# A change to a kernel

A Trainium2 kernel in raw Bass. Each change is traced through the code before it is run; then its result is given, and at the end why.

## The inputs

From the reference program:

~~~python
D_MODEL = 1024
BATCH = 1
SEQ = 256
DEPTH = 2
N_MIXERS = 2
GRID_W = 64
Q_BLOCK = 128
EPS = 1e-6
A_HEAD_DIM = 64
A_N_HEADS = D_MODEL // (2 * A_HEAD_DIM)
A_ROT = A_HEAD_DIM // 4
ROPE_THETA_1D = 500000.0
B_HEAD_DIM = 128
B_N_HEADS = D_MODEL // B_HEAD_DIM
B_N_KV = max(1, B_N_HEADS // 4)
B_GROUP = B_N_HEADS // B_N_KV
ROPE_THETA_AXIAL = 10000.0
D_FF = -(-8 * D_MODEL // (3 * 256)) * 256
N_A_LAYERS = (DEPTH + 1) // 2
N_B_LAYERS = DEPTH // 2
DEPTH_2 = 1
GMLP_WIDTH = 768
GMLP_GROUPS = 4
GMLP_GROUP_DIM = GMLP_WIDTH // GMLP_GROUPS
GMLP_CHUNK = 128
HEAD_DIM = 64
HEADS_PER_GROUP = 4
DILATED_GROUPS = ((128, 1), (512, 4), (2048, 16))
N_ATTN_GROUPS = 3
N_ATTN_HEADS = N_ATTN_GROUPS * HEADS_PER_GROUP
ATTN_WIDTH = N_ATTN_HEADS * HEAD_DIM
ATTN_OUT_WIDTH = HEADS_PER_GROUP * HEAD_DIM
ATTN_BLOCK = 128
ROPE_THETA = 500000.0
ROT_DIM = HEAD_DIM // 4
N_BRANCHES = 2
IN_WIDTH = 2 * GMLP_WIDTH + 3 * ATTN_WIDTH + N_BRANCHES * D_MODEL
D_FF_2 = 2816
def setup_inputs(seed=0):
    out = dict(first_inputs(seed))
    for name, value in second_inputs(seed + 1).items():
        if name != "x":
            out[name + "_2"] = value
    return out
def setup_inputs(seed=0):
    import zlib
    import numpy as np
    out = dict(_drawn_inputs(seed))
    spreads = {}
    factors = {'ada_b': 2.785,
     'norm1_g': 8.0,
     'norm2_g': 5.829,
     'a_lam_q1': 3.585,
     'a_lam_k1': 8.0,
     'a_lam_q2': 8.0,
     'a_subln_g': 8.0,
     'b_qnorm_g': 8.0,
     'b_knorm_g': 8.0,
     'mix_norm_g_2': 4.736,
     'gmlp_norm_g_2': 8.0,
     'ffn_norm_g_2': 10.926,
     'conv_b_2': 31.464,
     'final_norm_g_2': 8.064}
    for name, (base, spread) in spreads.items():
        noise = np.random.default_rng([zlib.crc32(name.encode()), seed]).standard_normal(out[name].shape)
        drawn = base * np.exp(spread * noise) if base else spread * noise
        out[name] = __import__('jax').numpy.asarray(drawn.astype(out[name].dtype))
    for name, factor in factors.items():
        out[name] = (out[name] * factor).astype(out[name].dtype)
    return out
~~~

## The kernel

This version passes the check below. Parts that the changes do not touch are left out, as marked.

~~~python
import math
from contextlib import ExitStack
import numpy as np
import concourse.bass as bass
from concourse import mybir
F32 = mybir.dt.float32
F32R = mybir.dt.float32r
I32 = mybir.dt.int32
ALU = mybir.AluOpType
ACT = mybir.ActivationFunctionType
AX = mybir.AxisListType
P = 128
D = 1024
S = 256
T = S // P
KD = D // P
# ... lines 17 to 19 left out
HC = CH // 2
# ... lines 21 to 28 left out
QKV_A, WO_A, IN_0, OUT_0, QKV_B, WO_B, IN_1, OUT_1 = 0, 24, 32, 76, 98, 110, 118, 162
IN_C, TAIL_C, BR_A, BR_B, OUT_C, UP_C, DOWN_C, END = 184, 228, 230, 236, 238, 246, 290, 312
RAW = 4
SPL = 6
# ... lines 33 to 35 left out
CHUNK_DONE_A = {7: 0, 9: 1, 11: 2, 15: 3, 19: 4, 23: 5}
BANKS_FREE_A = {12: 2, 20: 4}
ADA_SLOTS = 4
# ... lines 39 to 46 stand in the diff
    after.update(dict(zip(range(80, 88), (98, 99, 104, 105, 114, 115, 116, 117))))
# ... lines 48 to 65 stand in the diff
def pieces(o):
    return ((0, 4), (4, 8)) if o == 4 else ((0, 2), (2, 4), (4, 6), (6, 8))
def pieces_done(o, t, p):
    first = sum(2 * len(pieces(n)) for n in range(o))
# ... lines 70 to 81 left out
def first_steps(steps, n):
    return {step: index for step, index in steps.items() if index < n}
# ... lines 84 to 88 left out
def program(nc, x_in, c_in, ada_w, ada_b, norm1_g, norm2_g, a_w_qkv, a_w_o, lq1, lk1, lq2, lk2,
# ... lines 90 to 93 left out
    with ctx:
        def sem(name):
            return ctx.enter_context(nc.semaphore(name))
# ... lines 97 to 99 left out
        ada = sb("ada", [P, ADA_SLOTS, 2, CH])
# ... lines 101 to 106 left out
        ones = sb("ones", [P, P])
        vecs = sb("vecs", [P, 237])
        cond = sb("cond", [P, KD])
# ... lines 110 to 112 left out
        stat = sb("stat", [P, 188])
# ... lines 114 to 131 left out
        prob_a = at_u("prob_a", [P, 2, 2, T, S], 4096)
        rope_t = at_u("rope_t", [P, T, 32, 16], 4096)
        wgt = at_u("wgt", [P, 2, T, S], 6144)
        wgtT = at_u("wgtT", [P, 2, T, S], 7168)
        att = at_u("att", [P, T, D], 8192)
# ... lines 137 to 183 left out
        bank = [ctx.enter_context(nc.psum_tensor(f"bank{n}", [P, CH], F32)) for n in range(8)]
        N1_V, N2_V, MIX_V, FFN_V, SUB_V, BSP_V, CONV_V, ADAB_V = 0, 16, 32, 40, 48, 49, 53, 141
        SS, RSTD, MX, NMX, DEN, RDEN, MISC = 0, 20, 40, 72, 104, 136, 168
        MEAN, MEAN_Y, ROOT, ROOT_Y = 176, 180, 184, 186
        neg_lam = stat[:, MISC:MISC + 1]
        raw_in = [sem(f"raw_in{n}") for n in range(RAW)]
        early_in = [sem(f"early_in{n}") for n in range(EARLY)]
        ada_in = [sem(f"ada_in{n}") for n in range(ADA_SLOTS)]
        hi_done = sem("hi_done")
# ... lines 193 to 198 stand in the diff
        ada_col = sem("ada_col")
        c_load = sem("c_load")
# ... lines 201 to 233 left out
        sc_ok, nmx_ok, exp_ok, wgt_ok, wgt_t, wgt_ev, pv_ok, o_sq, o_ok = (
            sem(n) for n in ("sc_ok", "nmx_ok", "exp_ok", "wgt_ok", "wgt_t", "wgt_ev", "pv_ok", "o_sq", "o_ok"))
# ... lines 236 to 258 left out
        def ada_tile(a):
            n = a % ADA_SLOTS
            if ADA_SLOTS <= a < ADA_SLOTS + EARLY:
                return early[:, a - ADA_SLOTS], early_in[a - ADA_SLOTS], 16
            if a < 16:
                return ada[:, n], ada_in[n], 16 if a < ADA_SLOTS else 32
            return ada[:, n], ada_in[n], 16 * ((a - 16) // ADA_SLOTS + (2 if n < 2 else 3))
        block = ctx.enter_context(nc.Block())
        @block.sync
        def _(sp):
            def slot_free(m, turn=None):
                m = at(m, turn, LOOP)
                for a, q in sorted(LOAD_BEFORE.items()):
                    if q == m:
                        load_ada(a)
                if m >= RAW:
                    sp.wait_ge(lo_done, m - RAW + 1)
            def load_wide(m, w, u, c0, turn=None, n=CH, per=2 * CH):
                slot_free(m, turn)
                src = w.rearrange("(k p) n -> p k n", p=P)[:, 2 * u:2 * u + 2, cols(c0, turn, per, n)]
                sp.dma_start(raw[:, m % RAW], src).then_inc(raw_in[m % RAW], 32)
            def load_pair(m, w, u, c0, turn=None):
                slot_free(m, turn)
                v = w.rearrange("(k p) n -> p k n", p=P)
                for half in range(2):
                    src = v[:, 2 * u:2 * u + 2, cols(half * FF + c0, turn, CH, HC)]
                    sp.dma_start(raw[:, m % RAW, :, half * HC:(half + 1) * HC], src).then_inc(raw_in[m % RAW], 16)
            def load_tall(m, w, k):
                slot_free(m)
                sp.dma_start(raw[:, m % RAW], w[k * P:(k + 1) * P, :].rearrange("p (a n) -> p a n", a=2)).then_inc(
                    raw_in[m % RAW], 32)
            def load_ada(a):
                g, k = divmod(a, 8)
                layer, j = divmod(g, 6)
# ... lines 293 to 300 stand in the diff
                    src = ada_w[layer][k * P:(k + 1) * P, j * D:(j + 1) * D].rearrange("p (a n) -> p a n", a=2)
                sp.dma_start(tile, src).then_inc(arrived, 16)
            sp.dma_start(c_rows[:], c_in[0].rearrange("(k p) -> k p", p=P)).then_inc(c_load, 16)
            def load_a(m):
                c, u = TILES_A[m]
                load_wide(QKV_A + m, a_w_qkv[0], u, c * CH)
            for a in range(2):
                load_ada(a)
            for t in range(T):
                sp.dma_start(x[:, t], x_in[0, t * P:(t + 1) * P, :]).then_inc(x_load, 16)
# ... lines 311 to 359 left out
            for j in range(2):
                slot_free(TAIL_C + j)
                src = w_in_c[0].rearrange("(k p) n -> p k n", p=P)[:, 4 * j:4 * j + 4, 11 * CH:W2_COLS]
                sp.dma_start(raw[:, (TAIL_C + j) % RAW].rearrange("p a (b n) -> p (a b) n", b=2), src).then_inc(
# ... lines 364 to 377 left out
            for t in range(T):
                sp.wait_ge(out_d, t + 1)
                sp.dma_start(out[0, t * P:(t + 1) * P, HALF:D], xn[:, t, HALF:D]).then_inc(stored, 16)
            sp.wait_ge(stored, 32 * T)
        def acc_of(g):
            if g in (1, 8):
                return gate_row[:] if g == 1 else ada_late[:]
            if g in (2, 5):
# ... lines 386 to 391 stand in the diff
            power = [0]
            nc.gpsimd.memset(ident[:], 0.0).then_inc(const_ok, 1)
            nc.gpsimd.memset(ones[:], 1.0).then_inc(const_ok, 1)
# ... lines 395 to 398 left out
            def bias_row(g):
                layer, j = divmod(g, 6)
                n = GATES.index(g)
                if n:
                    pool.wait_ge(bias_in, 16 * n)
                nc.gpsimd.memset(acc_of(g), 0.0).then_inc(bias_zero, 1)
                pool.wait_ge(bias_zero, n + 1)
                pool.dma_start(acc_of(g)[0:1], ada_b[layer:layer + 1, j * D:(j + 1) * D]).then_inc(bias_in, 16)
            bias_row(2)
            def inv_sqrt(first, n, width):
                nc.gpsimd.tensor_scalar(stat[:, RSTD + first:RSTD + first + n], stat[:, SS + first:SS + first + n],
                                        1.0 / width, EPS, ALU.mult, ALU.add).then_inc(pre_tmp, 1)
# ... lines 411 to 419 left out
            def root(r, with_y=False):
# ... lines 421 to 424 left out
                for t in range(T):
                    mean, after, mean_y, after_y, first, second = (stat[:, c:c + 1] for c in (
                        MEAN + 2 * t, MEAN + 2 * t + 1, MEAN_Y + 2 * t, MEAN_Y + 2 * t + 1, ROOT + t, ROOT_Y + t))
                    if with_y:
                        pool.wait_ge(part_sx, 2 * t + 2)
                        step(nc.gpsimd.tensor_scalar(first, mean, after, EPS, ALU.add, ALU.add))
                        step(nc.gpsimd.tensor_scalar(second, first, EPS, mean_y, ALU.mult, ALU.add))
                        pool.wait_ge(part_sq, 4 * r + 2 * t + 2)
                        step(nc.gpsimd.tensor_scalar(second, second, after_y, None, ALU.add))
                        nc.gpsimd.tensor_tensor(second, second, half[:, 0:1], ALU.pow).then_inc(root_ok, 1)
                        nc.gpsimd.tensor_tensor(first, first, half[:, 0:1], ALU.pow).then_inc(root_x, 1)
                    else:
                        pool.wait_ge(part_sq, 4 * r + 2 * t + 2)
                        step(nc.gpsimd.tensor_scalar(first, mean, after, EPS, ALU.add, ALU.add))
                        nc.gpsimd.tensor_tensor(first, first, half[:, 0:1], ALU.pow).then_inc(root_ok, 1)
            norm(0)
            pool.wait_ge(ada_done, 8)
# ... lines 442 to 451 left out
            pool.wait_ge(ada_done, 12)
# ... lines 453 to 459 left out
            for h in range(8):
# ... lines 461 to 465 left out
                nc.gpsimd.tensor_tensor(factor, factor, stat[:, RDEN + 4 * h:RDEN + 4 * h + 2], ALU.mult).then_inc(qk_r, 1)
# ... lines 467 to 492 left out
            pool.wait_ge(ada_red, COLUMN[9] + 1)
# ... lines 494 to 508 left out
        def _(act):
            def split(m, turn=None):
                if m >= END:
                    return
                m = at(m, turn, LOOP)
                act.wait_ge(raw_in[m % RAW], 32 * (m // RAW + 1))
                if m >= SPL:
                    act.wait_ge(mm_done, m - SPL + 1)
                nc.scalar.activation(w_hi[:, m % SPL], raw[:, m % RAW], ACT.Copy).then_inc(hi_done, 1)
# ... lines 518 to 602 left out
            nc.scalar.activation(stat[:, MISC + 7:MISC + 8], ones[:, 0:1], ACT.Silu)
            act.wait_ge(setup_t, 1)
            nc.scalar.activation(cond[:], bank[5][:, 0:KD], ACT.Silu).then_inc(setup, 1)
# ... lines 606 to 630 left out
            split(0)
            high_0(0)
            high_0(1)
            for m in range(1, SPL + AHEAD):
                split(m)
            high_0(2)
            high_0(3)
            def exp_a(i):
                act.wait_ge(nmx_ok, i + 1)
                for c in range(2):
                    for t in range(T):
                        n = 4 * i + 2 * c + t
                        last = nc.scalar.activation(
                            prob_a[:, i % 2, c, t], bank[SCORE_BANKS_A[i] + c][:, t * S:(t + 1) * S], ACT.Exp,
                            bias=stat[:, NMX + n:NMX + n + 1], scale=0.125, accum_out=stat[:, DEN + n:DEN + n + 1])
                last.then_inc(exp_ok, 1)
# ... lines 647 to 651 left out
            for m in range(24):
# ... lines 653 to 658 left out
                    take_chunk_a(CHUNK_DONE_A[m + LEAD_EV])
                if m == 22:
# ... lines 661 to 667 stand in the diff
                    nc.scalar.activation(w_spT[:], bank[7][:].rearrange("p (g t) -> p g t", g=4), ACT.Copy).then_inc(setup, 1)
                if m == 9:
                    act.wait_ge(setup_v, 1)
                    nc.scalar.activation(stat[:, MISC + 4:MISC + 6], stat[:, MISC + 2:MISC + 4], ACT.Exp).then_inc(setup, 1)
            def high_a(p):
                act.wait_ge(t_done, 4 * TURNED[1] + p + 1)
                nc.scalar.activation(h_hi[:, 2 * p:2 * p + 2], bank[PAIR_BANKS_A[p]][:].rearrange("p (k s) -> p k s", k=2),
# ... lines 675 to 696 stand in the diff
            for m in range(WO_A, IN_0 - SKEW):
                split(m + SPL)
# ... lines 699 to 712 left out
            def feed_forward(base, f, gate_n):
                for j in range(4):
                    split(base + SPL + j)
                silu(base, f, 0, 0)
                for turn in range(5):
                    for j in range(LOOP):
                        if j % 4 == 3:
                            u_high(f, j // 4, j // 4, turn)
                        split(base + 4 + SPL + j, turn)
# ... lines 722 to 725 left out
                for k in range(KF - SKEW):
                    if k == 3:
                        u_high(f, NCH_FF - 1, 0)
                    split(base + 4 * NCH_FF + SPL + k)
# ... lines 730 to 750 left out
            def exp_b(i):
                act.wait_ge(nmx_ok, 8 + i + 1)
                if i >= 2:
                    act.wait_ge(wgt_t, 8 + i - 1)
                for t in range(T):
                    n = 2 * i + t
                    last = nc.scalar.activation(prob_b[:, i % 2, t], bank[4 + i % 3][:, t * S:(t + 1) * S], ACT.Exp,
                                                bias=stat[:, NMX + n:NMX + n + 1], scale=stat[:, RDEN + n:RDEN + n + 1],
                                                accum_out=stat[:, DEN + n:DEN + n + 1])
                last.then_inc(exp_ok, 1)
            def take_probs(i):
                act.wait_ge(wgt_t, 8 + i + 1)
# ... lines 763 to 916 left out
            for j in range(4):
                split(UP_C + SPL + j)
            take_first()
            for c in range(NCH_FF - 1):
                for j in range(4):
                    split(UP_C + 4 * c + 4 + SPL + j)
# ... lines 923 to 926 left out
            for k in range(KF):
                if k == 2:
                    gelu(NCH_FF - 1, 0)
                split(DOWN_C + SPL + k)
# ... lines 931 to 946 left out
        def _(v_):
            ve = nc.vector
            chain = [0]
            def link(ins):
                chain[0] += 1
                ins.then_inc(dve, 1)
                v_.wait_ge(dve, chain[0])
            def low(m, turn=None):
# ... lines 955 to 960 left out
                if m in TAKE_AFTER:
                    take_vector(TAKE_AFTER[m])
                for a, q in FOLD_AFTER.items():
                    if q == m:
                        fold(a)
            def fold(a):
                g, k = divmod(a, 8)
                tile, arrived, count = ada_tile(a)
                acc, w = acc_of(g), tile.rearrange("p a n -> p (a n)")
                v_.wait_ge(arrived, count)
                if k == 0:
# ... lines 972 to 978 stand in the diff
                                                op1=ALU.add).then_inc(ada_done, 1)
# ... lines 980 to 986 stand in the diff
                    else:
                        link(last)
                        link(ve.transpose(w, acc))
                        v_.wait_ge(ada_red, COLUMN[g])
                        ve.tensor_reduce(block_sums[:], w.rearrange("p (b r) -> p b r", r=32), AX.X, ALU.add).then_inc(ada_done, 1)
            def take_vector(g):
                v_.wait_ge(ada_red, COLUMN[g] + 1)
                if g in BY_BLOCKS:
                    for b in range(4):
                        lanes = slice(32 * b, 32 * b + 32)
                        last = ve.tensor_tensor(mod[lanes, 8 * g:8 * g + 8],
                                                bank[6][lanes, 0:32].rearrange("p (q b) -> p b q", b=4)[:, b],
                                                vecs[lanes, ADAB_V + 8 * g:ADAB_V + 8 * g + 8], ALU.add)
                    last.then_inc(ada_col, 1)
                    return
                ve.tensor_tensor(mod[:, 8 * g:8 * g + 8], sums_of(g), vecs[:, ADAB_V + 8 * g:ADAB_V + 8 * g + 8],
                                 ALU.add).then_inc(ada_col, 1)
            def make_gains(first, g):
                v_.wait_ge(ada_col, COLUMN[g] + 1)
                ve.scalar_tensor_tensor(out=gains[:], in0=mod[:, 8 * g:8 * g + 8], scalar=1.0,
                                        in1=vecs[:, first:first + KD], op0=ALU.add, op1=ALU.mult).then_inc(gain_ok, 1)
            def operand(v, gain=None, shift=None, column=None, then=None):
                def affine(kk):
                    v_.wait_ge(t_done, 4 * TURNED[v] + kk + 1)
                    for k in (2 * kk, 2 * kk + 1):
                        last = ve.tensor_scalar(hf[:, k], bank[4 + kk][:, k % 2 * S:(k % 2 + 1) * S], gain[:, k:k + 1],
                                                0.0 if shift is None else shift[:, k:k + 1], ALU.mult, ALU.add)
                    last.then_inc(hf_ok, 1)
                for kk in range(4):
# ... lines 1016 to 1026 left out
                    elif column is None:
# ... lines 1028 to 1034 left out
            def part_residual(r, s, done, t, n, gated=None, banks=(0, 1, 2, 3)):
# ... lines 1036 to 1040 left out
                if gated is not None:
                    v_.wait_ge(gate_ok, 2 * gated + 2)
                    link(ve.tensor_tensor(res[:, 2 * t + n], bank[banks[2 * n + t]][:], gate_row[:, span], ALU.mult))
# ... lines 1044 to 1046 left out
                ve.tensor_tensor(x[:, t, span], more, x[:, t, span], ALU.add).then_inc(part_x, 1)
# ... lines 1048 to 1105 left out
            def modulate(h):
                v_.wait_ge(ada_red, h + 1)
                part = lambda row, first: row[:, first:first + 16].rearrange("p (v h q) -> p h v q", v=2, h=2)[:, h]
                ve.tensor_tensor(part(mod, 0), sums_of(h).rearrange("p (v q) -> p v q", v=2), part(vecs, ADAB_V),
                                 ALU.add).then_inc(ada_col, 1)
                v_.wait_ge(ada_col, h + 1)
# ... lines 1112 to 1145 left out
            def minus_lambda():
                v_.wait_ge(side_in, 16 * SIDE)
                for n in range(2):
                    ins = ve.tensor_tensor_reduce(out=lam_v[:, 2 * n], in0=lam_v[:, 2 * n], in1=lam_v[:, 2 * n + 1], scale=1.0,
                                                  scalar=0.0, op0=ALU.mult, op1=ALU.add,
                                                  accum_out=stat[:, MISC + 2 + n:MISC + 3 + n])
                ins.then_inc(setup_v, 1)
            def minus_lambda_end():
                v_.wait_ge(setup, 4)
                link(ve.tensor_tensor(neg_lam, stat[:, MISC + 5:MISC + 6], stat[:, MISC + 4:MISC + 5], ALU.subtract))
                link(ve.tensor_scalar(neg_lam, neg_lam, LAM_INIT, None, ALU.subtract))
                link(ve.tensor_scalar(stat[:, MISC + 6:MISC + 7], vecs[:, SUB_V:SUB_V + 1], 1.0 - LAM_INIT, None, ALU.mult))
            def angles():
                link(ve.tensor_copy(pos_f[:], pos_i[:]))
                link(ve.tensor_tensor(ang[:], pos_f[:].unsqueeze(2).to_broadcast([P, T, 8]),
# ... lines 1161 to 1164 left out
                for q, quarter in enumerate((math.pi / 2, 0.0)):
                    n, r = ang_n[:, :, q], ang_r[:, :, q]
                    link(ve.tensor_scalar(n, ang[:], 1 / TWO_PI, quarter / TWO_PI, ALU.mult, ALU.add))
                    link(ve.tensor_scalar(n, n, ROUND, None, ALU.add))
                    link(ve.tensor_scalar(n, n, ROUND, None, ALU.subtract))
                    link(ve.scalar_tensor_tensor(out=r, in0=n, scalar=-hi, in1=ang[:], op0=ALU.mult, op1=ALU.add))
                    link(ve.scalar_tensor_tensor(out=r, in0=n, scalar=-mid, in1=r, op0=ALU.mult, op1=ALU.add))
                    link(ve.scalar_tensor_tensor(out=r, in0=n, scalar=-lo, in1=r, op0=ALU.mult, op1=ALU.add))
                    link(ve.tensor_scalar(r, r, quarter, None, ALU.add))
                    link(ve.tensor_scalar(r, r, PI_IN, -PI_IN, ALU.min, ALU.max))
# ... lines 1175 to 1179 left out
                link(ve.tensor_copy(rope_c_sb[:, :, 1, 8:16], ang_r[:, :, 1]))
            PI_IN = float(np.nextafter(np.float32(math.pi), np.float32(0)))
            def rotate(first, heads, table, tmp, need):
# ... lines 1183 to 1189 left out
                link(last)
                for t in range(T):
                    last = ve.tensor_tensor(q[:, t], q[:, t], table[:, t, 0].unsqueeze(1).to_broadcast([P, heads, 16]), ALU.mult)
                link(last)
                for t in range(T):
                    last = ve.tensor_tensor(q[:, t], q[:, t], tmp[:, t], ALU.add)
                last.then_inc(rope_ok, 1)
            def max_a(i):
# ... lines 1198 to 1200 left out
                    last = ve.tensor_reduce(stat[:, n:n + 2], bank[SCORE_BANKS_A[i] + c][:].rearrange("p (t s) -> p t s", t=2),
                                            AX.X, ALU.max)
# ... lines 1203 to 1208 stand in the diff
                if m == 13:
                    rotate(1024, 16, rope_a_sb, rope_t[:, :, 16:32], 4)
                if m == 18:
# ... lines 1212 to 1217 stand in the diff
                    minus_lambda()
                if m == 10:
                    minus_lambda_end()
            NH = 8
            def low_a(p):
                v_.wait_ge(h_hi_ok, 4 * OLD[1] + p + 1)
                ve.scalar_tensor_tensor(out=h_lo[:, 2 * p:2 * p + 2], in0=bank[PAIR_BANKS_A[p]][:].rearrange("p (k s) -> p k s", k=2),
                                        scalar=stat[:, MISC + 6:MISC + 7], in1=h_hi[:, 2 * p:2 * p + 2].bitcast(F32),
# ... lines 1226 to 1253 stand in the diff
            low_a(1)
            scale_a(5)
            low(QKV_A + SPL + 22)
            scale_a(6)
            low(QKV_A + SPL + 23)
            scale_a(7)
# ... lines 1260 to 1266 stand in the diff
                low(IN_0)
                low(IN_0 + 1)
# ... lines 1269 to 1297 left out
            def squares_b(h0, h1):
                q = proj[:, 0, h0 * P:h1 * P].rearrange("p (h d) -> p h d", d=P)
                link(ve.tensor_tensor(square_d[:, 0:h1 - h0], q, q, ALU.mult))
                ve.tensor_reduce(stat[:, SS:SS + 20].rearrange("p (h t) -> p t h", t=2)[:, 0, h0:h1], square_d[:, 0:h1 - h0],
                                 AX.X, ALU.add).then_inc(qk_sq0, 1)
            def rotate_b(h0, h1, a):
# ... lines 1304 to 1314 left out
                link(last)
                link(ve.tensor_tensor(to, q, table_b[:, :, a, 0].unsqueeze(2).to_broadcast([P, T, h1 - h0, P]), ALU.mult))
                return ve.tensor_tensor(to, to, swap_b[:, :, h0:h1], ALU.add)
# ... lines 1318 to 1339 left out
            def norm_b(i):
                v_.wait_ge(exp_ok, 8 + i + 1)
# ... lines 1342 to 1345 left out
                last.then_inc(wgt_ok, 1)
# ... lines 1347 to 1436 left out
            def mask_and_max(i):
# ... lines 1438 to 1440 left out
                for t, (first, width) in enumerate(((0, P), (384, S))):
                    for g in range(3):
                        c0 = first + g * width
# ... lines 1444 to 1492 left out
            def merge(t, n):
# ... lines 1494 to 1500 left out
                ve.tensor_tensor(merged[:, t, span], merged[:, t, span], product[:, t], ALU.add).then_inc(merge_ok, 1)
# ... lines 1502 to 1588 left out
        def _(pe):
            mm = nc.tensor.matmul
# ... lines 1591 to 1628 left out
            def first_wide(m0, o, src):
                for t in range(T):
                    for u in range(4):
# ... lines 1632 to 1637 left out
                        for k in range(2):
                            hi, lo = (h[:, 2 * u + k, t * P:(t + 1) * P] for h in (h_hi, h_lo))
                            mm(bank[t][:], hi, w_hi[:, s, k], start=(u == 0 and k == 0), stop=False)
                            mm(bank[t][:], hi, w_lo[:, s, k], start=False, stop=False)
                            last = mm(bank[t][:], lo, w_hi[:, s, k], start=False, stop=(u == 3 and k == 1))
                        if t == T - 1:
                            last.then_inc(mm_done, 1)
            def part_tall(m0, a_hi, a_lo, k0, count, t, n, base=0, only=False, last_k=True, wait_low=None, mid=None,
                          banks=(0, 1, 2, 3)):
                for j in range(count):
                    if wait_low is not None:
                        wait_low(j)
                    if mid is not None and j == count // 2:
# ... lines 1651 to 1655 left out
                    mm(out_, hi, w_hi[:, s, n], start=(only and j == 0), stop=False)
                    mm(out_, hi, w_lo[:, s, n], start=False, stop=False)
                    last = mm(out_, lo, w_hi[:, s, n], start=False, stop=(last_k and j == count - 1))
# ... lines 1659 to 1661 left out
            def last_tall(m0, a_hi, a_lo, k0, count=SKEW, base=0, only=False, between=None, mid=None, wait_low=None,
                          after_first=None, banks=(0, 1, 2, 3)):
                for t in range(T):
                    for n in range(2):
                        last = part_tall(m0, a_hi, a_lo, k0, count, t, n, base, only, wait_low=wait_low, banks=banks,
# ... lines 1667 to 1673 left out
            def half_transposes(o, t, src, halves=(0, 1)):
                for h in halves:
                    if o == 4:
                        pe.wait_ge(merge_ok, 2 * h + t + 1)
                    elif o == 5:
# ... lines 1679 to 1689 left out
            def transposes(v, src):
                for t in range(T):
                    pe.wait_ge((xn0, xn1)[t], TURNED[v] + 1)
                    for kk in range(4):
# ... lines 1694 to 1696 left out
                            last = nc.tensor.transpose(bank[4 + kk][:, k * S + t * P:k * S + (t + 1) * P],
                                                       src[:, t, (2 * kk + k) * P:(2 * kk + k + 1) * P], ident[:])
# ... lines 1699 to 1705 stand in the diff
                    pe.wait_ge(lane_ok, 8)
# ... lines 1707 to 1722 stand in the diff
            pe.wait_ge(const_ok, 4)
            pe.wait_ge(c_load, 16)
# ... lines 1725 to 1730 left out
            reduce_vector(0)
            def tile_a(m):
                c, u = TILES_A[m]
                wide(QKV_A + m, u, BANKS_A[c], 0, wait_operand=True)
            for m in range(8):
# ... lines 1736 to 1738 left out
                if m == 4:
                    reduce_vector(1)
# ... lines 1741 to 1753 left out
            def scores_a(i):
                if i == 0:
                    pe.wait_ge(qk_a, 5)
                    pe.wait_ge(evac, 5)
                if i == 1:
                    pe.wait_ge(qk_a, 6)
                if i == 2:
                    pe.wait_ge(qk_a, 8)
                if i == 3:
                    pe.wait_ge(evac, 6)
                if i >= 2:
                    pe.wait_ge(exp_ok, i - 1)
                for t in range(T):
                    for c in range(2):
                        last = mm(bank[SCORE_BANKS_A[i] + c][:, t * S:(t + 1) * S], qkT[64 * c:64 * c + 64, i, t * P:(t + 1) * P],
                                  qkT[64 * c:64 * c + 64, 8 + i, :], start=True, stop=True)
                last.then_inc(sc_ok, 1)
            for m in range(8, 24):
# ... lines 1772 to 1777 left out
                if m in BANKS_FREE_A:
                    pe.wait_ge(evac, BANKS_FREE_A[m])
# ... lines 1780 to 1786 stand in the diff
                if p == 2:
                    pe.wait_ge(wgt_ev, 8)
                if p in (1, 3):
                    pe.wait_ge(h_lo_ok, 4 * OLD[1] + (p + 1) // 2)
                for t in range(T):
                    for k in range(2):
                        last = nc.tensor.transpose(bank[PAIR_BANKS_A[p]][:, k * S + t * P:k * S + (t + 1) * P],
                                                   att[:, t, (2 * p + k) * P:(2 * p + k + 1) * P], ident[:])
                last.then_inc(t_done, 1)
            def turn_a(h):
                pe.wait_ge(wgt_ok, h + 1)
                if h == 0:
                    pe.wait_ge(exp_ok, 2)
                if h:
                    pe.wait_ge(wgt_ev, h)
                for t in range(T):
                    for k in range(2):
                        last = nc.tensor.transpose(bank[4][:, k * S + t * P:k * S + (t + 1) * P],
                                                   wgt[:, h % 2, t, k * P:(k + 1) * P], ident[:])
# ... lines 1806 to 1816 stand in the diff
                if k == 0:
# ... lines 1818 to 1831 stand in the diff
            out_a(1)
            times_v_a(6)
            times_v_a(7)
# ... lines 1835 to 1842 stand in the diff
                      after_first=lambda: gate(0, 1),
                      mid=lambda: half_transposes(0, 0, xn),
# ... lines 1845 to 1906 left out
            def prob_transposes_b(h):
                pe.wait_ge(wgt_ok, 8 + h + 1)
# ... lines 1909 to 1912 left out
                last.then_inc(wgt_t, 1)
# ... lines 1914 to 2112 left out
            def first_transposes():
                pe.wait_ge(av_ok, 1)
                for half_, bk in enumerate((4, 6)):
                    for k in range(2):
                        for t in range(T):
                            c0 = half_ * HC + k * P
# ... lines 2119 to 2182 left out
~~~

## The check

Each version is built for the chip and then run in the instruction-level simulator with its race detector on. The run must end, and the outputs must be finite and agree with the reference within bounds. A version can fail by a data race, a semaphore race, a deadlock, NaN or inf, wrong values, a read of memory that it has not written, or a refusal by the build. The simulator fills memory that was never written with NaN and refuses most reads of bytes that still belong to an earlier tile.

## Change 1, to the kernel above

~~~diff
--- before.py
+++ after.py
@@ -39,8 +39,8 @@
 EARLY = 10
 VECTORS = 12
 def fold_table():
-    after = dict(zip(range(16, 36), (8, 9, 10, 11, 12, 14, 15, 16, 18, 19, 20, 22, 23, 24, 26, 27, 28, 28, 29, 29)))
-    after.update({36: 31, 37: 31, 38: 31, 39: 31})
+    after = dict(zip(range(16, 30), (8, 9, 10, 11, 12, 14, 15, 16, 18, 19, 20, 22, 23, 24)))
+    after.update({32: 27, 33: 28, 34: 28, 35: 29, 36: 29, 37: 30, 38: 31, 39: 31})
     for a0, q0 in ((40, 39), (48, 52), (56, 65), (64, 78)):
         after.update({a0 + n: q0 + n * 4 // 3 for n in range(8)})
     after.update(dict(zip(range(72, 80), (88, 89, 91, 92, 93, 94, 96, 97))))
@@ -48,18 +48,23 @@
     after.update({88 + n: 130 + 3 * n for n in range(8)})
     return after
 FOLD_AFTER = fold_table()
-LOAD_BEFORE = {**FOLD_AFTER, 33: 29, 34: 30, 35: 31, 36: 32, 37: 32, 38: 33, 39: 33}
+LOAD_BEFORE = {**FOLD_AFTER, 30: 25, 31: 26, 32: 28, 33: 29, 34: 30, 35: 30, 36: 31, 37: 32, 38: 32, 39: 33}
+DIRECT = (30, 31)
 REDUCE_AFTER = {59: 6, 72: 7, 93: 9}
 TAKE_AFTER = {68: 6, 81: 7, 99: 9}
 GATES = (2, 5, 8, 11)
 BY_BLOCKS = (6, 7, 9)
+WIDE_SUMS = 4
 COLUMN = {g: n for n, g in enumerate(g for g in range(VECTORS) if g not in GATES)}
 SHARED_WITH = {4: 0, 6: 4, 7: 6, 9: 7, 10: 3}
 QK_STEPS_A = {13: 0, 14: 1, 15: 2, 16: 3, 18: 4, 19: 5, 20: 6, 21: 7}
 LEAD, LEAD_EV, AHEAD = 3, 2, 2
 SCORE_BANKS_A = (0, 4, 0, 2, 0, 2, 0, 2)
-PAIR_BANKS_A = (5, 5, 4, 5)
-PV_BANKS_A = (5, 6, 7, 5, 6, 7, 6, 7)
+PAIR_BANKS_A = (6, 6, 4, 6)
+def pv_slot(h):
+    return (5, 7)[h // 2 % 2], h % 2 * S
+def folded(a):
+    return a - sum(d < a for d in DIRECT)
 CHUNKS_B = (2, 0, 1)
 K_STEP_B, K_SCALE_STEP_B = 3, 5
 SKEW = 4
@@ -193,6 +198,7 @@
         lo_done = sem("lo_done")
         mm_done = sem("mm_done")
         ada_done = sem("ada_done")
+        direct_done = sem("direct_done")
         table_ok = sem("table_ok")
         lane_ok, blocks_ok = sem("lane_ok"), sem("blocks_ok")
         ada_red = sem("ada_red")
@@ -293,8 +299,10 @@
                 tile, arrived, _ = ada_tile(a)
                 if a in (14, 15):
                     sp.wait_ge(ada_done, a - 14 + 3)
-                if a >= 18:
-                    sp.wait_ge(ada_done, a - ADA_SLOTS + 1)
+                if a - ADA_SLOTS in DIRECT:
+                    sp.wait_ge(direct_done, DIRECT.index(a - ADA_SLOTS) + 1)
+                elif a >= 18:
+                    sp.wait_ge(ada_done, folded(a - ADA_SLOTS + 1))
                 if a < 16:
                     src = ada_w[0][k * P:(k + 1) * P, 0:2 * D].rearrange("p (v h n) -> p h v n", v=2, h=2)[:, g]
                 else:
@@ -386,6 +394,8 @@
                 return ada_u[:]
             return ada_row[:] if g in (3, 10) else ada_acc[:].rearrange("p a n -> p (a n)")
         def sums_of(g):
+            if g == WIDE_SUMS:
+                return bank[6][:].rearrange("p (q r) -> p q r", r=64)[:, :, 0]
             return bank[0 if g == 0 else 6][:, 0:8]
         @block.gpsimd
         def _(pool):
@@ -661,7 +671,7 @@
                     take_chunk_a(5)
                 if m in (20, 21):
                     exp_a(m - 20)
-                if AHEAD <= m < 23:
+                if AHEAD <= m < 22:
                     split(QKV_A + SPL + m)
                 if m == 8:
                     act.wait_ge(setup_t, 3)
@@ -675,22 +685,24 @@
                                      ACT.Copy, scale=stat[:, MISC + 6:MISC + 7]).then_inc(h_hi_ok, 1)
             NH = 8
             for i in range(NH + 3):
-                if 2 <= i < NH:
-                    exp_a(i)
                 if 2 <= i < NH + 2:
                     h = i - 2
                     act.wait_ge(wgt_t, h + 1)
                     nc.scalar.activation(wgtT[:, h % 2], bank[4][:].rearrange("p (k s) -> p k s", k=2),
                                          ACT.Copy).then_inc(wgt_ev, 1)
+                if 2 <= i < NH:
+                    exp_a(i)
                 if i in (8, 9):
                     high_a(i - 8)
                 if i == 10:
+                    split(QKV_A + SPL + 22)
                     split(QKV_A + SPL + 23)
                 if i >= 3:
                     h = i - 3
+                    b, c0 = pv_slot(h)
                     act.wait_ge(pv_ok, h + 1)
                     for t in range(T):
-                        last = nc.scalar.activation(att[:, t, h * P:(h + 1) * P], bank[PV_BANKS_A[h]][:, t * P:(t + 1) * P],
+                        last = nc.scalar.activation(att[:, t, h * P:(h + 1) * P], bank[b][:, c0 + t * P:c0 + (t + 1) * P],
                                                     ACT.Square, scale=stat[:, RDEN + 4 * h + t:RDEN + 4 * h + t + 1],
                                                     accum_out=stat[:, SS + 2 * h + t:SS + 2 * h + t + 1])
                     last.then_inc(o_sq, 1)
@@ -972,7 +984,7 @@
                     if g in SHARED_WITH:
                         v_.wait_ge(ada_red, COLUMN[SHARED_WITH[g]] + 1)
                     if g:
-                        v_.wait_ge(ada_done, a)
+                        v_.wait_ge(ada_done, folded(a))
                     if g in GATES:
                         v_.wait_ge(bias_in, 16 * (GATES.index(g) + 1))
                         ve.scalar_tensor_tensor(out=acc, in0=w, scalar=cond[:, 0:1], in1=acc, op0=ALU.mult,
@@ -980,7 +992,7 @@
                     else:
                         ve.tensor_scalar(acc, w, cond[:, 0:1], None, ALU.mult).then_inc(ada_done, 1)
                 else:
-                    v_.wait_ge(ada_done, a)
+                    v_.wait_ge(ada_done, folded(a))
                     last = ve.scalar_tensor_tensor(out=acc, in0=w, scalar=cond[:, k:k + 1], in1=acc, op0=ALU.mult, op1=ALU.add)
                     if k < 7 or g not in BY_BLOCKS:
                         last.then_inc(ada_done, 1)
@@ -1203,6 +1215,18 @@
                 link(last)
                 ve.tensor_scalar(stat[:, NMX + 4 * i:NMX + 4 * i + 4], stat[:, MX + 4 * i:MX + 4 * i + 4], -0.125, None,
                                  ALU.mult).then_inc(nmx_ok, 1)
+            def weight_a(h):
+                v_.wait_ge(exp_ok, h + 1)
+                r = stat[:, RDEN + 4 * h:RDEN + 4 * h + 4]
+                link(ve.reciprocal(r, stat[:, DEN + 4 * h:DEN + 4 * h + 4]))
+                link(ve.scalar_tensor_tensor(out=r[:, 2:4], in0=r[:, 2:4], scalar=neg_lam, in1=stat[:, DEN + 4 * h:DEN + 4 * h + 2],
+                                             op0=ALU.mult, op1=ALU.mult))
+                if h >= 2:
+                    v_.wait_ge(wgt_t, h - 1)
+                for t in range(T):
+                    last = ve.scalar_tensor_tensor(out=wgt[:, h % 2, t], in0=prob_a[:, h % 2, 1, t], scalar=r[:, 2 + t:3 + t],
+                                                   in1=prob_a[:, h % 2, 0, t], op0=ALU.mult, op1=ALU.add)
+                last.then_inc(wgt_ok, 1)
             for m in range(21):
                 if m == 8:
                     rotate(0, 16, rope_a_sb, rope_t[:, :, 0:16], 2)
@@ -1212,6 +1236,8 @@
                     max_a(0)
                 if m == 19:
                     max_a(1)
+                if m == 20:
+                    weight_a(0)
                 if m:
                     low(QKV_A + SPL + m)
                 if m == 7:
@@ -1226,28 +1252,19 @@
                                         op0=ALU.mult, op1=ALU.subtract).then_inc(h_lo_ok, 1)
             def scale_a(h):
                 v_.wait_ge(qk_r, h + 1)
-                for t in range(T):
-                    last = ve.tensor_scalar(att[:, t, h * P:(h + 1) * P], bank[PV_BANKS_A[h]][:, t * P:(t + 1) * P],
+                b, c0 = pv_slot(h)
+                for t in range(T):
+                    last = ve.tensor_scalar(att[:, t, h * P:(h + 1) * P], bank[b][:, c0 + t * P:c0 + (t + 1) * P],
                                             stat[:, RSTD + 2 * h + t:RSTD + 2 * h + t + 1], None, ALU.mult)
                 last.then_inc(o_ok, 1)
-            for i in range(1, NH + 1):
+            for i in range(2, NH + 1):
                 if 5 <= i <= 8:
                     scale_a(i - 5)
-                if 2 <= i < NH:
+                if i < NH:
                     max_a(i)
-                if 1 <= i <= NH:
-                    h = i - 1
-                    v_.wait_ge(exp_ok, h + 1)
-                    r = stat[:, RDEN + 4 * h:RDEN + 4 * h + 4]
-                    link(ve.reciprocal(r, stat[:, DEN + 4 * h:DEN + 4 * h + 4]))
-                    link(ve.scalar_tensor_tensor(out=r[:, 2:4], in0=r[:, 2:4], scalar=neg_lam, in1=stat[:, DEN + 4 * h:DEN + 4 * h + 2],
-                                                 op0=ALU.mult, op1=ALU.mult))
-                    if h >= 2:
-                        v_.wait_ge(wgt_t, h - 1)
-                    for t in range(T):
-                        last = ve.scalar_tensor_tensor(out=wgt[:, h % 2, t], in0=prob_a[:, h % 2, 1, t], scalar=r[:, 2 + t:3 + t],
-                                                       in1=prob_a[:, h % 2, 0, t], op0=ALU.mult, op1=ALU.add)
-                    last.then_inc(wgt_ok, 1)
+                if i == 7:
+                    take_vector(3)
+                weight_a(i - 1)
             low_a(0)
             scale_a(4)
             low(QKV_A + SPL + 21)
@@ -1260,7 +1277,6 @@
             for m in range(WO_A, WO_A + 2):
                 low_a(2 + m - WO_A)
                 low(m + SPL)
-            take_vector(3)
             def gains_2():
                 take_vector(4)
                 make_gains(N2_V, 4)
@@ -1699,7 +1715,7 @@
                         if t == T - 1:
                             last.then_inc(t_done, 1)
             def reduce_vector(g):
-                pe.wait_ge(ada_done, 8 * (g + 1))
+                pe.wait_ge(ada_done, folded(8 * (g + 1)))
                 if g:
                     pe.wait_ge(ada_col, COLUMN[g])
                 if g in BY_BLOCKS:
@@ -1707,16 +1723,38 @@
                     mm(bank[6][:, 0:32], same_lane[:].rearrange("p a n -> p (a n)"), block_sums[:], start=True,
                        stop=True).then_inc(ada_red, 1)
                     return
+                if g == WIDE_SUMS:
+                    for q in range(8):
+                        last = mm(bank[6][:, 64 * q:64 * q + 64], acc_of(g)[:, q * P:(q + 1) * P], ones[:, 0:64],
+                                  start=True, stop=True)
+                    last.then_inc(ada_red, 1)
+                    return
                 for q in range(8):
                     last = mm(sums_of(g)[:, q:q + 1], acc_of(g)[:, q * P:(q + 1) * P], ones[:, 0:1], start=True, stop=True)
                 last.then_inc(ada_red, 1)
+            def direct(a, q0):
+                g, k = divmod(a, 8)
+                tile, arrived, count = ada_tile(a)
+                pe.wait_ge(arrived, count)
+                for q in range(q0, q0 + 4):
+                    last = mm(sums_of(g)[:, q:q + 1], tile.rearrange("p a n -> p (a n)")[:, q * P:(q + 1) * P],
+                              cond[:, k:k + 1], start=(a == DIRECT[0] and q == 0), stop=False)
+                if q0 == 4:
+                    last.then_inc(direct_done, 1)
+            def add_folded(g, q0):
+                pe.wait_ge(ada_done, folded(8 * (g + 1)))
+                for q in range(q0, q0 + 4):
+                    last = mm(sums_of(g)[:, q:q + 1], acc_of(g)[:, q * P:(q + 1) * P], ones[:, 0:1], start=False,
+                              stop=(q == 7))
+                if q0 == 4:
+                    last.then_inc(ada_red, 1)
             def reduce_after(m):
                 if m in REDUCE_AFTER:
                     reduce_vector(REDUCE_AFTER[m])
             def gate(n, h):
                 g = GATES[n]
                 if h == 0:
-                    pe.wait_ge(ada_done, 8 * (g + 1))
+                    pe.wait_ge(ada_done, folded(8 * (g + 1)))
                 if 2 * n + h:
                     pe.wait_ge(gate_ok, 2 * n + h)
                 mm(bank[7][:], ones[:], acc_of(g)[:, h * CH:(h + 1) * CH], start=True, stop=True).then_inc(gate_mm, 1)
@@ -1780,7 +1818,6 @@
                 if m in (21, 22):
                     scores_a(m - 21)
                 tile_a(m)
-            scores_a(2)
             NH = 8
             def pair_a(p):
                 pe.wait_ge(o_ok, (4, 4, 6, 8)[p])
@@ -1806,11 +1843,12 @@
                 last.then_inc(wgt_t, 1)
             def times_v_a(h):
                 pe.wait_ge(wgt_ev, h + 1)
-                if h >= 3:
-                    pe.wait_ge(o_ok, h - 2 if h < 6 else h - 1)
+                if h >= 4:
+                    pe.wait_ge(o_ok, h - 3)
+                b, c0 = pv_slot(h)
                 for t in range(T):
                     for k in range(2):
-                        last = mm(bank[PV_BANKS_A[h]][:, t * P:(t + 1) * P], wgtT[:, h % 2, k, t * P:(t + 1) * P],
+                        last = mm(bank[b][:, c0 + t * P:c0 + (t + 1) * P], wgtT[:, h % 2, k, t * P:(t + 1) * P],
                                   proj[:, k, 2048 + h * P:2048 + (h + 1) * P], start=(k == 0), stop=(k == 1))
                 last.then_inc(pv_ok, 1)
             def out_a(k):
@@ -1818,14 +1856,28 @@
                     pe.wait_ge(exp_ok, NH)
                 pe.wait_ge(h_lo_ok, 4 * OLD[1] + k // 2 + 1)
                 tall(WO_A + k, h_hi, h_lo, k, k == 0, False)
-            for i in range(2, NH + 1):
-                if 3 <= i < NH:
-                    scores_a(i)
-                turn_a(i - 2)
-                if i == NH:
+            turn_a(0)
+            scores_a(2)
+            scores_a(3)
+            direct(30, 0)
+            for h in range(6):
+                turn_a(h + 1)
+                if h == 5:
+                    pe.wait_ge(ada_col, COLUMN[3] + 1)
                     pair_a(0)
-                if i >= 3:
-                    times_v_a(i - 3)
+                times_v_a(h)
+                if h < 4:
+                    scores_a(h + 4)
+                if h == 0:
+                    direct(30, 4)
+                if h == 1:
+                    direct(31, 0)
+                if h == 2:
+                    direct(31, 4)
+                if h == 3:
+                    add_folded(3, 0)
+                if h == 4:
+                    add_folded(3, 4)
             turn_a(7)
             out_a(0)
             pair_a(1)
@@ -1835,8 +1887,6 @@
             pair_a(2)
             out_a(2)
             out_a(3)
-            pe.wait_ge(o_ok, 7)
-            reduce_vector(3)
             pair_a(3)
             gate(0, 0)
             last_tall(WO_A + KD - SKEW, h_hi, h_lo, KD - SKEW, between=lambda: reduce_vector(4),
~~~

### Trace

1. Hunks in order.
- Tables: tiles 30 and 31 leave `FOLD_AFTER` for `DIRECT`; load steps move; `PAIR_BANKS_A` becomes (6, 6, 4, 6); `pv_slot` uses halves of banks 5 and 7; `folded` renumbers `ada_done`.
- New semaphore `direct_done`; `load_ada` waits on it for a = 34, 35.
- `sums_of(4)` becomes a stride-64 view of bank 6.
- ScalarE: `split(28)` moves to i == 10; the `wgtT` copy precedes `exp_a(i)`; Square reads `pv_slot`.
- VectorE: `folded` waits; `weight_a(0)` moves to m == 20; `scale_a` reads `pv_slot`; `take_vector(3)` moves to i == 7.
- TensorE: wide `reduce_vector(4)`, new `direct` and `add_folded` into bank 6, `o_ok` wait h − 3, reordered loop; `pe.wait_ge(o_ok, 7)` and `reduce_vector(3)` removed.

2. `ada_done` counts. Folds 0 to 29 give 30; fold(32) waits `folded(32)` = 30 and makes 31. `add_folded(3)` waits 30, which means folds 24 to 29 are done. `reduce_vector(4)` waits `folded(40)` = 38, the count after fold 39. Loads: a = 32 waits `folded(29)` = 29 (fold 28), a = 33 waits 30 (fold 29), a = 36 waits `folded(33)` = 31 (fold 32). Each names the previous user of slot a % 4.

3. Slots of the direct tiles. Tile 30 is slot 2, count 16 × (3 + 3) = 96; tile 34 reuses it after `direct_done` 1, raised by the last matmul of `direct(30, 4)`. Tile 35 waits for 2. The Trainium skill, page "TensorE: Matmul & The Clock Gate", states that matmuls complete in program order, so that increment also covers `direct(30, 0)`. Operands are a [128, 128] SBUF slice and `cond[:, k:k + 1]`, the shapes of the old reduce; `cond` was written by the Silu long before.

4. Deadlock over loads? `load_ada(34)` stands in `slot_free(30)` and blocks the queue until `direct(30, 4)` at h = 0; `load_ada(35)` blocks until h = 2. Tile 30 loads at `slot_free(25)`, after `ada_done` 27 (fold 26, at low(20)). Tile 31 loads at `slot_free(26)` after fold 27 at low(22). Both lie inside the m loop. Raw tile 27 needs `lo_done` 24, tile 28 needs 25 and fold 28 at low(23), tile 29 needs 26 and fold 29 at low(24). `split(28)` and `split(29)` need `mm_done` 23 and 24, from tiles 22 and 23. low(27) then folds 32, loaded before raw 28; low(28) folds 33 and 34, whose `direct_done` 1 came at h = 0. No load waits on something that follows it.

5. Deadlock in attention? `weight_a(0)` waits `exp_ok` 1 from ScalarE's m = 20, which needs `nmx_ok` 1 from `max_a(0)`, issued earlier. `turn_a(0)` needs `wgt_ok` 1 and `exp_ok` 2 (m = 21). ScalarE at i: copy(i − 2) needs turn(i − 2), exp(i) needs max(i), Square(i − 3). `times_v_a(4)` waits `o_ok` 1: `scale_a(0)` at VectorE i = 5 follows `weight_a(3)` and Square(0), all reachable at h ≤ 3. `take_vector(3)` at i = 7 waits for `add_folded(3, 4)` at h = 4, which needs `turn_a(5)` (`weight_a(5)`, i = 6) and `scale_a(0)`. At h = 5, `turn_a(6)` needs `weight_a(6)`, issued after that take. `pair_a(0)` needs `o_ok` 4, `scale_a(3)` at i = 8. The chain ends without a cycle.

6. Bank 6 accumulation. `direct(30, 0)` sets start only at q = 0; the Trainium skill, page "PSUM — Partial Sum Buffer", says this clears the bits of the whole bank, so columns 1 to 7 overwrite first and accumulate afterwards. No other printed matmul touches bank 6 between `direct(30, 0)` and `add_folded(3, 4)`. `pair_a(0)` writes bank 6 only after `ada_col` ≥ COLUMN[3] + 1 = 3. Pair 1 and pair 3 wait on `h_lo_ok` +1 and +2, covering the readers of pairs 0 and 1. `BANKS_A` and the call site of `reduce_vector(4)` are left out.

7. PV slots: h0 → bank 5 columns 0:256, h1 → bank 5 256:512, h2 → bank 7 low, h3 → bank 7 high, h4 → bank 5 low, h5 → bank 5 high. The same bytes recur at distance 4, and `o_ok` ≥ h − 3 is `scale_a(h − 4)`, so byte reuse is ordered. The start flags act on groups issued one after another, so the sums stay right.

8. Do two engines meet on one bank? The same PSUM page says that different columns of one bank and quadrant still collide, reads against reads included. `times_v_a(0)` raises `pv_ok` 1. ScalarE at i = 3 runs copy(1) (`wgt_ev` 2), `exp_a(3)`, then Square(0) reading bank 5 columns 0:256. TensorE's `times_v_a(1)` waits only `wgt_ev` 2, since h < 4, and writes bank 5 columns 256:512. Before it stands `turn_a(2)`, waiting `wgt_ok` 3, which follows `exp_ok` 3 from i = 2, and `wgt_ev` 2. Neither wait follows Square(0), which comes later in ScalarE's stream, and Square(0) waits only `pv_ok` 1. The write and the read of bank 5 are unordered in both directions. In the old code head 1 went to bank 6 and bank 5 was rewritten only at h = 3 behind `o_ok` 1.

9. The pattern repeats. `times_v_a(3)` into bank 7 is unordered with Square(2). `times_v_a(4)` waits `scale_a(0)` only, while `scale_a(1)` reads bank 5 high at i = 6. `scale_a(0)` on VectorE and Square(1) on ScalarE both read bank 5 with nothing printed between them.

10. The reorder on ScalarE and `prob_a`. `exp_a(i)` overwrites slot i % 2, last read by `weight_a(i − 2)`. It waits `nmx_ok` i + 1 from `max_a(i)`, issued after that weight on VectorE, and now also follows copy(i − 2), which waits `wgt_t` i − 1, behind `turn_a(i − 2)` and `wgt_ok` i − 1. That closes it. `scores_a(3)` writes banks 2 and 3 behind `evac` 6; `scores_a(2)` keeps `exp_ok` 1. `weight_a(0)` reads `neg_lam`, written by linked instructions at m = 10.

11. Wide sums. Eight matmuls fill 8 × 64 = 512 columns, one bank; `take_vector(4)` reads column 64q, each written by its own matmul. Group 4 shares `ada_acc` under the wait `ada_red` 1, unchanged. The removed `o_ok` 7 wait protected bank 6 from head 6's reader, and heads no longer use bank 6.

12. Weighing. Counts, slots and accumulation flags close, and no cycle appears. The open finding is step 8: TensorE's write of head 1 and ScalarE's Square of head 0 share bank 5 with no semaphore between them, on every schedule, and step 9 adds more such pairs. How finely the detector tracks PSUM the Trainium skill does not say; if it went by bytes alone, the version would pass. The forecast is a PSUM bank conflict reported as a data race, first at `times_v_a(1)` against Square(0).

Verdict before the run: it fails with a data race (chance of passing: 22 in 100).

### Result

The version failed with a data race.

~~~text
PsumBankConflict: PSUM bank conflict (core 0): PE WRITE(bank5) and the earlier Activation READ(bank5) both use PSUM bank 5, partitions 0-31, and nothing orders them: the earlier instruction is Activation instruction #100 and engine PE is only synchronized with Activation instructions through #94.
Prior Instruction I-1467 : ACT Activation out=[dt.float32@att_56_set+1024:[[2048, 128], [1, 128]], dt.float32@stat_set+1:[[188, 128], [1, 1]]] in=[dt.float32@bank5_set+128:[[512, 128], [1, 128]], 0, dt.float32@stat_set+137:[[188, 128], [1, 1]], 0] func=ActivationFunctionType.Square  update:S[o_sq]++1
Current Instruction I-5504 :  PE Matmult wait:S[wgt_ev]>=2 out=[dt.float32@bank5_set+256:[[512, 128], [1, 128]]] in=[dt.float32@proj_72_set+2176:[[11776, 128], [1, 128]], dt.float32@wgtT_55_set+512:[[1024, 128], [1, 128]]] start_tensor_calc=True stop_tensor_calc=False tile_size=(128, 128) tile_position=(0, 0) 
~~~

## Trying a fix

Steps 8 and 9 found it: PE's I-5504, `times_v_a(1)` into bank 5 columns 256:512, waits only `wgt_ev` 2. I-1467, Square(0), is Activation #100; PE knows #94. Repair: one head per bank, reused after `scale_a(h - 2)`; this covers bank 7 and both readers, and leaves bank 6 free.

~~~diff
--- before.py
+++ after.py
@@ -63,5 +63,5 @@
 PAIR_BANKS_A = (6, 6, 4, 6)
 def pv_slot(h):
-    return (5, 7)[h // 2 % 2], h % 2 * S
+    return (5, 7)[h % 2], 0
 def folded(a):
     return a - sum(d < a for d in DIRECT)
@@ -1844,6 +1844,6 @@
             def times_v_a(h):
                 pe.wait_ge(wgt_ev, h + 1)
-                if h >= 4:
-                    pe.wait_ge(o_ok, h - 3)
+                if h >= 2:
+                    pe.wait_ge(o_ok, h - 1)
                 b, c0 = pv_slot(h)
                 for t in range(T):
~~~

Heads alternate between banks 5 and 7, and `o_ok` h - 1 covers both readers of head h - 2. The new waits could deadlock. `scale_a(3)` follows `take_vector(3)`, but `add_folded(3, 4)` stands at h = 4, before `times_v_a(5)`. `times_v_a(6)` and `times_v_a(7)` regain their old counts, 5 and 6. What remains is a second fault hidden by the first, in bank 6 around `reduce_vector(4)` or left-out transposes. A pass is likely. Chance of passing: 79 in 100.

The patched version passed the check.

The pass confirms that the reported conflict is gone; the patched version was not run on a chip. The patch cures the fault. `pe.wait_ge(o_ok, h - 1)` orders the rewrite of a bank after its previous head was read. It gives up holding two heads in one bank: head 2 now waits for `scale_a(0)`. The unordered bank 7 pair of step 9 and its pair of readers on bank 5 were mended alongside, but not tested alone. That `o_ok` also covers ScalarE's Square of a head rests on Pool lines left out before the `qk_r` increment.

## Why change 1 failed

The rule comes from the Trainium skill, page "PSUM — Partial Sum Buffer": two engines must be ordered per bank and 32-partition quadrant, even on disjoint columns. Before the change, `PV_BANKS_A` sent head 1 to bank 6, and bank 5 was rewritten only behind `o_ok` 1.

A chip would be harmed whenever the two accesses overlap (not run): the page reports a `PSUM_COLLISION` error and mostly wrong reads.

The trace in hindsight. Step 8 decided it and named the reported pair. The message settles step 12's doubt: bytes alone are not what is tracked, since the two accesses share none.

Step 6, "the call site of `reduce_vector(4)`" left out, is false: `between=lambda: reduce_vector(4)` is printed.

Step 9, "`times_v_a(4)` waits `scale_a(0)` only", is false: `turn_a(5)` before it waits `wgt_ok` 6 from `weight_a(5)`, issued after `scale_a(1)` on VectorE, so that pair is ordered. Step 9's other two pairs (not reported by the run) vanish in the patched version, whose neighbouring heads use different banks.

Step 5's link from Square(0) to `scale_a(0)` rested on the same left-out Pool lines.

To carry over. When a change packs two outputs into column halves of one PSUM bank on the same 32-partition quadrants, check that any two accesses of that bank by different engines are ordered by semaphores: the matmul filling one half against every ScalarE and VectorE reader of the other half, and a ScalarE reader against a VectorE reader. A wait counted by byte reuse, like `o_ok` ≥ h − 3 here, does not by itself give that order.
